# Forward pass mixing convolution, HGRN, MoBA, sparse attention and feed-forward layers

A Trainium2 kernel in Tile, and a series of changes to it. Each change is traced through the code, then its result is given.

The residual `h` stays in SBUF as `[P, KT, T]`, and each layer adds its output to it bank by bank through `add_res`. Weight chunks arrive by sync-queue DMA in `raw` tiles, are split into a rounded `hi` and a remainder `lo` by the scalar and vector engines, and are multiplied in three products per block. Layers are built from Python generators, so projection and attention heads, and in some layers the output projection, are interleaved in the order of the `next` calls. PSUM tiles come from the `wk` and `acc` tags, one bank each, and normalisation factors are applied after the projections. The framework derives waits from the accesses to each tile and hands a tag's slots on in the order of first writes.

## The inputs

The reference program's inputs, by name, type and shape:

~~~text
x: float32 [1, 256, 1024]
norm_mix: float32 [2, 1024]
norm_ffn: float32 [2, 1024]
hgrn_w_in: float32 [1, 1024, 4096]
hgrn_lb_logits: float32 [2, 1024]
hgrn_out_norm: float32 [1, 1024]
hgrn_w_out: float32 [1, 1024, 1024]
moba_w_in: float32 [1, 1024, 3072]
moba_w_out: float32 [1, 1024, 1024]
rel_bias_table: float32 [32, 8]
ffn_w13: float32 [2, 1024, 5632]
ffn_w2: float32 [2, 2816, 1024]
final_norm: float32 [1024]
ffn_norm_2: float32 [2, 2, 1024]
ffn_w_gate_up_2: float32 [2, 2, 1024, 5632]
ffn_w_down_2: float32 [2, 2, 2816, 1024]
mix_norm_2: float32 [2, 1024]
conv_w_in_2: float32 [1, 1024, 3072]
conv_w_2: float32 [1, 3, 1024]
conv_w_out_2: float32 [1, 1024, 1024]
kv_norm_2: float32 [1024]
kv_w_2: float32 [1024, 1536]
cmp_pos_2: float32 [2, 32, 64]
cmp_w1_2: float32 [2, 2048, 256]
cmp_b1_2: float32 [2, 256]
cmp_w2_2: float32 [2, 256, 64]
k_norm_2: float32 [3, 64]
nsa_w_qg_2: float32 [1, 1024, 1072]
q_norm_2: float32 [1, 64]
nsa_w_o_2: float32 [1, 1024, 1024]
~~~

## The kernel

This version passes the check below. Parts that the changes do not touch are left out, as marked.

~~~python
import math
from collections import deque
from contextlib import ExitStack
import numpy as np
import concourse.bass as bass
import concourse.tile as tile
from concourse import mybir
from concourse._compat import with_exitstack
F32 = mybir.dt.float32
F32R = mybir.dt.float32r
I32 = mybir.dt.int32
AF = mybir.ActivationFunctionType
ALU = mybir.AluOpType
AX = mybir.AxisListType
P = 128
T = 256
D = 1024
KT = D // P
DFF = 2816
NJ = DFF // P
EPS = 1e-6
NEG = -1e30
LB_MIN = 2.0 ** -60
HALF_W = 1072
RAW_BUFS = 4
SPLIT_BUFS = 7
TAIL = 3
HOLD = 1
LAG = 4
FFN1, FFN2 = ("ffn_w13", "ffn_w2"), ("ffn_w_gate_up_2", "ffn_w_down_2")
def chunk_in(name, idx, *cols):
    return ("in", name, idx, cols)
def chunk_out(name, idx, i):
    return ("out", name, idx, i)
def chunk_cmp(s, i):
    return ("cmp", s, i)
def both(c):
    return [(c, 0), (c, 1)]
# ... lines 39 to 49 left out
CMP_AT = {5 + 9 * s + i: (s, i) for s in range(2) for i in range(4)}
def plan_out(w, idx):
    return [(chunk_out(w, idx, i), s) for i in range(4) for s in range(2)]
# ... lines 53 to 61 left out
def plan_moba():
    seq = []
    for p in range(4):
        for part in (0, 1, 2):
            seq += both(chunk_in("moba_w_in", (0,), (part * D + p * 256, 256)))
    return seq + plan_out("moba_w_out", (0,))
def plan_kv():
    seq = []
    for s in range(6):
        seq += both(chunk_in("kv_w_2", (), (s * 256, 256)))
    return seq
def plan_nsa():
    seq = []
    for g in range(4):
        seq += both(chunk_in("nsa_w_qg_2", (0,), (g * 256, 256), (D + g * 12, 12)))
    return seq + plan_out("nsa_w_o_2", (0,))
# ... lines 78 to 85 left out
def chunk_width(c):
    return KT * sum(n for _, n in c[3]) if c[0] == "in" else 2 * D
def pack_chunk(c, inputs):
    if c[0] == "cmp":
        w = inputs["cmp_w1_2"][c[1]].reshape(2, 2, 8, 64, 256)[:, c[2]]
# ... lines 91 to 97 left out
def chunks_of(plan):
    seen = {}
    for c, _ in plan:
        seen.setdefault(c, len(seen))
    return list(seen)
# ... lines 103 to 112 left out
GAIN, N_GAIN = gain_slots()
def pack_gains(inputs):
    out = np.zeros((P, N_GAIN), np.float32)
    for (name, r), c in GAIN.items():
        out[:, c:c + KT] = inputs[name].reshape(-1, D)[r].reshape(KT, P).T
    return out
LEVELS = (64, 32, 16, 8, 4, 2, 1)
def level_sums():
    u = np.arange(P)[:, None]
    t = np.arange(P)[None, :]
    m = []
    for b in LEVELS:
        mid = t // (2 * b) * (2 * b) + b
        m.append(np.where(t >= mid, (u >= mid) & (u <= t), (u > t) & (u < mid)))
    m = m[:4] + [u > t] + m[4:] + [u <= t]
    return np.concatenate(m, axis=1).astype(np.float32)
def level_masks():
    s = np.arange(P)[:, None]
    c = np.arange(64)[None, :]
    return np.stack([(s // b) == 2 * (c // b) for b in LEVELS], axis=1).astype(np.int32)
def t5_onehot():
    import jax.numpy as jnp
    n = np.arange(T)
    nf = jnp.maximum(n, 16).astype(jnp.float32)
    large = 16 + (jnp.log(nf / 16) / math.log(1024 / 16) * 16).astype(jnp.int32)
    bucket = np.asarray(jnp.where(n < 16, n, jnp.minimum(large, 31)))
    out = np.zeros((33, 384), np.float32)
    for i in range(384):
        d = i - 127
        out[bucket[d] if 0 <= d < T else 32, i] = 1.0
    return out
def const_arrays(inputs):
    return {"ident": np.eye(P, dtype=np.float32), "lsum": level_sums(), "lmask": level_masks(),
            "onehot": np.concatenate([t5_onehot(), pack_rel(inputs)], axis=1), "nsa_c": pack_nsa(inputs), "cmp_b1": pack_cmp_b1(inputs),
            "nmask": nsa_masks()}
C_QN, C_KN, C_RV, C_POS, C_W2 = 0, 1, 4, 6, 38
N_C = 38 + 256
def pack_nsa(inputs):
    out = np.zeros((P, N_C), np.float32)
    dup = lambda v: np.concatenate([v, v])
    out[:, C_QN] = dup(inputs["q_norm_2"][0])
    for i in range(3):
        out[:, C_KN + i] = dup(inputs["k_norm_2"][i])
    out[:, C_RV] = np.arange(P) >= 31
    out[:, C_RV + 1] = 1.0
    pos = inputs["cmp_pos_2"].reshape(2, 2, 16, 64)
    out[:, C_POS:C_POS + 32] = pos.transpose(1, 3, 0, 2).reshape(P, 32)
    out[:, C_W2:] = inputs["cmp_w2_2"].reshape(2, 2, P, 64).transpose(2, 0, 1, 3).reshape(P, 256)
    return out
def pack_cmp_b1(inputs):
    return np.repeat(inputs["cmp_b1_2"].reshape(1, 512), P, axis=0)
def nsa_masks():
    t = np.arange(P)[:, None]
    causal = np.where(np.arange(P)[None, :] <= t, 0.0, NEG)
    n = np.arange(64)[None, :]
    cmp = [np.where((n < 15) & (16 * n + 31 <= t + P * i), 0.0, NEG) for i in range(2)]
    return np.concatenate([causal] + [c for c in cmp for _ in range(2)], axis=1).astype(np.float32)
def pack_rel(inputs):
    return np.concatenate([inputs["rel_bias_table"], np.full((1, 8), NEG, np.float32)], axis=0)
class Net:
    def __init__(self, ctx, tc, aps, plan):
# ... lines 174 to 179 left out
        pool = lambda n, b, **k: ctx.enter_context(tc.tile_pool(name=n, bufs=b, **k))
# ... lines 181 to 198 left out
    def e4(self):
        return self.wp.tile([P, 1024], F32, tag="e4", bufs=4, name=self.name("e4"))
    def z_tiles(self):
        zh = self.wp.tile([P, T], F32R, tag="zh", bufs=8, name=self.name("zh"))
        zl = self.wp.tile([P, T], F32R, tag="zl", bufs=8, name=self.name("zl"))
        return zh, zl
    def name(self, s):
        self.uid += 1
        return f"{s}_{self.uid}"
    def feed(self, limit=None, half=None):
        while self.n_dma < min(len(self.chunks), self.n_full + RAW_BUFS, limit or len(self.chunks)) or half:
            i = self.n_dma - (half or 0)
            w = chunk_width(self.chunks[i])
            if not half:
                t = self.raw.tile([P, 2 * HALF_W], F32, tag="raw", name=f"raw{i}")
                self.raws[self.chunks[i]] = t
                self.left[self.chunks[i]] = 2
                self.n_dma += 1
            t = self.raws[self.chunks[i]]
            c = slice(0, w) if half is None else slice(half * w // 2, (half + 1) * w // 2)
            o = self.offs[i]
            src = self.aps["wts"][o:o + P * w].rearrange("(p c) -> p c", p=P)
            self.nc.sync.dma_start(t[:, c], src[:, c])
            if half:
                return
    def split_one(self):
        c, s = self.plan[self.n_split]
        w = chunk_width(c) // 2
        src = self.raws[c][:, s * w:(s + 1) * w]
        hi = self.hip.tile([P, HALF_W], F32R, tag="hi", name=f"hi{self.n_split}")
        lo = self.lop.tile([P, HALF_W], F32R, tag="lo", name=f"lo{self.n_split}")
        self.nc.scalar.activation(hi[:, :w], src, AF.Copy)
        self.nc.vector.tensor_sub(lo[:, :w], src, hi[:, :w].bitcast(F32))
        self.ready.append(((c, s), hi, lo))
        self.n_split += 1
        self.left[c] -= 1
        if not self.left[c]:
            del self.raws[c]
            self.n_full += 1
        self.feed()
    def pump(self, n, hold=HOLD):
        while n and self.n_split < len(self.plan) and self.n_split < self.n_used + SPLIT_BUFS - hold:
            self.split_one()
            n -= 1
# ... lines 243 to 248 left out
    def used(self, n=1):
        self.n_used += n
    def setup(self):
        nc = self.nc
        self.ident = self.cp.tile([P, P], F32, name="ident")
        self.ones = self.cp.tile([P, 1], F32, name="ones")
        self.gains = self.cp.tile([P, N_GAIN], F32, name="gains")
        self.nhalf = self.cp.tile([P, 8], F32, name="nhalf")
        self.h = self.res.tile([P, KT, T], F32, name="h")
        x_t = self.aps["x_t"]
        nc.gpsimd.memset(self.ones, 1.0)
        nc.gpsimd.memset(self.nhalf, -0.5)
        warm = self.sp.tile([P, 1], F32, tag="warm", bufs=1, name="warm")
        nc.scalar.activation(warm, self.ones, AF.Square)
# ... lines 263 to 271 left out
    def g(self, name, r, k):
        c = GAIN[name, r] + k
        return self.gains[:, c:c + 1]
    def new_x(self):
        xh = self.res.tile([P, KT, T], F32R, tag="xh", name=self.name("xh"))
        xl = self.res.tile([P, KT, T], F32R, tag="xl", name=self.name("xl"))
        return xh, xl
    def split_x(self, x, gain, k):
# ... lines 280 to 282 left out
        self.nc.vector.scalar_tensor_tensor(xl[:, k, :], self.h[:, k, :], g, xh[:, k, :].bitcast(F32),
                                            ALU.mult, ALU.subtract)
    def split(self, hi, lo, src):
        self.nc.scalar.activation(hi, src, AF.Copy)
        self.nc.vector.tensor_sub(lo, src, hi.bitcast(F32))
class Norm:
    def __init__(self, net, gain, final=None):
        self.net, self.gain, self.final = net, gain, final
        if final:
            self.gain = net.cp.tile([P, KT], F32, name="gain2")
            a, b = GAIN[final], GAIN[gain]
            net.nc.vector.tensor_mul(self.gain, net.gains[:, a:a + KT], net.gains[:, b:b + KT])
        self.x = net.new_x()
        n = 2 if final else 1
        self.sq = [[net.e4() for _ in range(2)] for _ in range(n)]
    def bank(self, b):
        for k in (2 * b, 2 * b + 1):
            self.net.split_x(self.x, self.gain, k)
        self.squares(b)
    def squares(self, b):
        net, nc = self.net, self.net.nc
        hb = net.h[:, 2 * b:2 * b + 2, :]
        c = slice((b % 2) * 512, (b % 2) * 512 + 512)
        nc.scalar.activation(self.sq[0][b // 2][:, c], hb.rearrange("p m t -> p (m t)"), AF.Square)
        if b == 3:
            if self.final:
                for k in range(KT):
                    nc.scalar.activation(self.sq[1][k // 4][:, k % 4 * T:(k % 4 + 1) * T], net.h[:, k, :], AF.Square,
                                         scale=net.g(*self.final, k))
            for a, c in self.sq:
                nc.vector.tensor_add(a, a, c)
                nc.vector.tensor_add(a[:, :512], a[:, :512], a[:, 512:])
                nc.vector.tensor_add(a[:, :T], a[:, :T], a[:, T:512])
    def pe1(self):
        net, nc = self.net, self.net.nc
        if not self.final:
            self.r = net.token_rms(self.sq[0][0][:, :T])
            return
        self.r1 = net.token_rms(self.sq[0][0][:, :T])
        self.r = net.token_rms(self.sq[1][0][:, :T], r=self.r1)
    def pe2(self):
        net = self.net
        self.rbc = net.bcast_tokens(self.r)
        if self.final:
            rb1 = net.bcast_tokens(self.r1)
            for k in range(KT):
                net.nc.vector.scalar_tensor_tensor(net.h[:, k, :], net.h[:, k, :], net.g(*self.final, k),
                                                   rb1[:, 0, :], ALU.mult, ALU.mult)
def token_rms(net, sq, pool=None, r=None):
    nc = net.nc
    pool, tag = (pool, "wk") if pool else (net.acc, "acc")
    ps = pool.tile([P, 512], F32, tag=tag, name=net.name("st"))
    for i in range(2):
        nc.tensor.matmul(ps[:, i:i + 1], sq[:, i * P:(i + 1) * P], net.ones, start=i == 0, stop=i == 1,
                         skip_group_check=True)
    ms = net.sp.tile([P, 2], F32, tag="ms", name=net.name("ms"))
    out = net.sp.tile([P, 2], F32, tag="r", name=net.name("r"))
# ... lines 340 to 349 left out
def bcast_tokens(net, r, pool=None):
    nc = net.nc
    pool, tag = (pool, "wk") if pool else (net.acc, "acc")
    ps = pool.tile([P, 512], F32, tag=tag, name=net.name("rb"))
# ... lines 354 to 356 left out
    rbc = net.wp.tile([P, 2, T], F32, tag="rbc", name=net.name("rbc"))
# ... lines 358 to 361 left out
def proj_t(net, key, x, ncol=256):
    nc = net.nc
    xh, xl = x
    ps = net.wk.tile([P, 512], F32, tag="wk", name=net.name("pj"))
    for s in range(2):
        hi, lo = net.take((key, s))
        for kk in range(4):
            k = 4 * s + kk
            for m in range(2):
                c = kk * ncol + m * P
                o = ps[:, m * T:(m + 1) * T]
                for q, (a, b) in enumerate(((hi, xh), (hi, xl), (lo, xh))):
                    nc.tensor.matmul(o, a[:, c:c + P], b[:, k, :], start=(k == 0 and m == 0 and q == 0),
                                     stop=(k == KT - 1 and q == 2), skip_group_check=True)
        net.used()
        if s == 0:
            yield
    return ps
def proj_n(net, key, x, ncol=256, banks=1):
    nc = net.nc
    xh, xl = x
    ps = [net.wk.tile([P, 512], F32, tag="wk", name=net.name("pn")) for _ in range(banks)]
# ... lines 384 to 397 left out
class Down:
    def __init__(self, net, n):
        self.net, self.n = net, n
        self.ps = None
    def part(self, j, w, z, banks=range(4)):
        net, nc = self.net, self.net.nc
        if self.ps is None:
            self.ps = [net.acc.tile([P, 512], F32, tag="acc", name=net.name("dn")) for _ in range(4)]
        (hi, lo), (zh, zl) = w, z
        for b in banks:
            for m in range(2):
                c = (2 * b + m) * P
                o = self.ps[b][:, m * T:(m + 1) * T]
                for q, (a, x) in enumerate(((hi, zh), (hi, zl), (lo, zh))):
                    nc.tensor.matmul(o, a[:, c:c + P], x, start=(j == 0 and m == 0 and q == 0),
                                     stop=(j == self.n - 1 and q == 2), skip_group_check=True)
    def tail(self, rest, post):
        def pre(b):
            for j, w, z in rest[:-1]:
                self.part(j, w, z, (b,))
# ... lines 418 to 425 left out
def add_res(net, b, ps):
    h = net.h[:, 2 * b:2 * b + 2, :]
    net.nc.vector.tensor_add(h, ps.rearrange("p (m t) -> p m t", m=2), h)
def ffn(net, norm, w1, i1, w2, i2, post, scale=1.0, lag=LAG, side=None):
# ... lines 430 to 434 left out
    def evac(j):
        ps = banks.pop(j)
        t = net.wp.tile([P, 512], F32, tag="ft", name=net.name("ft"))
# ... lines 438 to 478 left out
def conv_mixer(net, norm, post):
    with net.tc.tile_pool(name="conv", bufs=2) as pool:
        yield from conv_body(net, norm, post, pool)
def conv_body(net, norm, post, pool):
# ... lines 483 to 485 left out
    for p in range(4):
        ps = {}
        for i, part in enumerate((1, 2, 0)):
# ... lines 489 to 495 left out
            if part == 2:
                rb = norm.rbc.rearrange("p m t -> p (m t)")
                c = pool.tile([P, 512], F32, tag="cc", name=net.name("cc"))
                v = pool.tile([P, 2, T + 2], F32, tag="cv", name=net.name("cv"))
# ... lines 500 to 505 left out
                o = pool.tile([P, 2, T], F32, tag="co", name=net.name("co"))
# ... lines 507 to 531 left out
def hgrn(net, norm, post):
    nc = net.nc
    with net.tc.tile_pool(name="hgrn", bufs=1) as hp:
        lsum = hp.tile([P, 9 * P], F32R, name="lsum")
        lmask = hp.tile([P, 7, 64], I32, name="lmask")
        nc.scalar.dma_start(lmask, net.aps["lmask"])
        lf = hp.tile([P, KT, T], F32, name="lf")
        st = lf.rearrange("p k t -> p (k t)")[:, :9 * P]
        nc.scalar.dma_start(st, net.aps["lsum"])
        nc.vector.tensor_copy(lsum, st)
        lg = [net.gains[:, GAIN["hgrn_lb_logits", r]:][:, :KT] for r in range(2)]
        mx = hp.tile([P, KT], F32, name="lmx")
        e0 = hp.tile([P, KT], F32, name="le0")
        e1 = hp.tile([P, KT], F32, name="le1")
        lb = hp.tile([P, KT], F32, name="lb")
        oml = hp.tile([P, KT], F32, name="oml")
        noml = hp.tile([P, KT], F32, name="noml")
# ... lines 549 to 556 left out
        nc.vector.tensor_scalar(lb, lb, LB_MIN, None, ALU.max)
        nc.vector.tensor_scalar(oml, lb, -1.0, 1.0, ALU.mult, ALU.add)
        nc.vector.tensor_scalar(noml, oml, -1.0, None, ALU.mult)
        hgain = hp.tile([P, KT], F32, name="hgain")
        nc.vector.tensor_scalar(hgain, net.gains[:, GAIN["hgrn_out_norm", 0]:][:, :KT], 0.5, None, ALU.mult)
        kk = hp.tile([P, KT, T], F32, name="kk")
        ssum = hp.tile([P, T], F32, name="ssum")
        q_t, og_t, inp_t, z = {}, {}, {}, {}
        rb = {}
        def r2(i):
            return norm.rbc[:, i, :].unsqueeze(1).to_broadcast([P, 2, T])
        def bank(ps):
            return ps.rearrange("p (m t) -> p m t", m=2)
        def forget(p, ps):
            s = lf[:, 2 * p:2 * p + 2, :]
            nc.vector.tensor_mul(s, bank(ps), r2(0))
            nc.scalar.activation(s, s, AF.Sigmoid)
        def gate_chunk(p):
            ps = yield from proj_t(net, chunk_in("hgrn_w_in", (0,), (D + p * 256, 256)), norm.x)
            net.pump(2)
            return ps
        def project():
            for p in range(4):
                if p == 0:
                    held = yield from gate_chunk(0)
                    norm.pe1()
                    yield
                    ps = yield from gate_chunk(1)
                    norm.pe2()
                    nc.vector.tensor_scalar(norm.rbc[:, 1, :], norm.rbc[:, 1, :], 0.5, None, ALU.mult)
                    forget(0, held)
                    forget(1, ps)
                    yield
                elif p == 2:
                    for pp in (2, 3):
                        ps = yield from gate_chunk(pp)
                        forget(pp, ps)
                        yield
                if p % 2 == 0:
                    for k in range(2 * p, 2 * p + 4):
                        nc.scalar.activation(kk[:, k, :], lf[:, k, :], AF.Identity, scale=noml[:, k:k + 1],
                                             bias=oml[:, k:k + 1])
                        nc.scalar.activation(lf[:, k, :], lf[:, k, :], AF.Ln, scale=oml[:, k:k + 1],
                                             bias=lb[:, k:k + 1])
                ps = yield from proj_t(net, chunk_in("hgrn_w_in", (0,), (p * 256, 256)), norm.x)
                x = net.wp.tile([P, 512], F32, tag="ft", name=net.name("hx"))
                q = hp.tile([P, 2, T], F32, tag="hq", bufs=2, name=net.name("hq"))
                nc.vector.tensor_mul(bank(x), bank(ps), r2(1))
                nc.scalar.activation(q, bank(x), AF.Tanh)
                net.pump(2)
                nc.vector.scalar_tensor_tensor(q, q, 1.0, bank(x), ALU.add, ALU.mult)
                q_t[p] = q
                yield
                ps, = yield from proj_n(net, chunk_in("hgrn_w_in", (0,), (2 * D + p * 256, 256)), norm.x)
                inp = hp.tile([P, 2, T], F32, tag="hin", bufs=2, name=net.name("hin"))
                for i in range(2):
                    nc.scalar.activation(inp[:, i, :], ps[:, i * T:(i + 1) * T], AF.Copy, scale=norm.r[:, i:i + 1])
                inp_t[p] = inp
                net.pump(2)
                yield
                ps = yield from proj_t(net, chunk_in("hgrn_w_in", (0,), (3 * D + p * 256, 256)), norm.x)
                og = hp.tile([P, 2, T], F32, tag="hog", bufs=2, name=net.name("hog"))
                nc.vector.tensor_mul(og, bank(ps), r2(1))
                nc.scalar.activation(og, og, AF.Tanh)
                net.pump(2)
                og_t[p] = og
                yield
        def head(h):
            p, m = h // 2, h % 2
            q = q_t[p]
            ps = net.wk.tile([P, 512], F32, tag="wk", name=net.name("lt"))
            for i in range(2):
                nc.tensor.transpose(ps[:, i * P:(i + 1) * P], lf[:, h, i * P:(i + 1) * P], net.ident)
            fh = hp.tile([P, T], F32R, tag="fh", bufs=2, name=net.name("fh"))
            fl = hp.tile([P, T], F32R, tag="fl", bufs=2, name=net.name("fl"))
            net.split(fh, fl, ps[:, :T])
            yield
            eq, ek = [], []
            for i in range(2):
                c = slice(i * P, (i + 1) * P)
                pe = [net.wk.tile([P, 512], F32, tag="wk", name=net.name("pe")) for _ in range(2)]
                for s, a in enumerate((0, 512 + i * P)):
# ... lines 639 to 652 left out
            sc = hp.tile([P, 3, P], F32, tag="hs", bufs=2, name=net.name("hs"))
            for i in range(2):
                c = slice(i * P, (i + 1) * P)
                pos = (0, 1, 2, 3, 5 - i, 6 - i, 7 - i)
                ps = [net.acc.tile([P, 512], F32, tag="acc", name=net.name("sc")) for _ in range(2)]
                ps = [x[:, j * P:(j + 1) * P] for x in ps for j in range(4)]
                nc.tensor.matmul(ps[0], kk[:, h, c], q[:, m, c], start=True, stop=True)
                for l in range(7):
                    nc.tensor.matmul(ps[1 + l], ek[i][:, pos[l], :], eq[i][:, pos[l], :], start=True, stop=True)
                o = sc[:, 2 * i, :]
                nc.vector.tensor_mul(o, ps[0], net.ident)
# ... lines 664 to 666 left out
                if i == 1:
                    pc = net.wk.tile([P, 512], F32, tag="wk", name=net.name("sx"))
                    nc.tensor.matmul(pc[:, :P], ek[0][:, 4, :], eq[1][:, 7, :], start=True, stop=True)
                    nc.scalar.activation(sc[:, 1, :], pc[:, :P], AF.Copy)
                yield
            og, inp = og_t[p], inp_t[p]
            po = net.wk.tile([P, 512], F32, tag="wk", name=net.name("ho"))
            c = slice(m * P, (m + 1) * P)
            nc.tensor.matmul(po[:, :T], inp[:, 0, c], sc[:, 0:2, :].rearrange("p a b -> p (a b)"), start=True, stop=False,
                             skip_group_check=True)
            nc.tensor.matmul(po[:, P:T], inp[:, 1, c], sc[:, 2, :], start=False, stop=True, skip_group_check=True)
            zf = hp.tile([P, T], F32, tag="hz", bufs=2, name=net.name("hz"))
            so = hp.tile([P, T], F32, tag="hso", bufs=2, name=net.name("hso"))
            nc.vector.scalar_tensor_tensor(zf, og[:, m, :], 1.0, po[:, :T], ALU.add, ALU.mult)
            nc.scalar.activation(so if h else ssum, po[:, :T], AF.Square)
            z[h] = net.z_tiles()
            hg = hgain[:, h:h + 1]
            nc.scalar.activation(z[h][0], zf, AF.Copy, scale=hg)
            nc.vector.scalar_tensor_tensor(z[h][1], zf, hg, z[h][0].bitcast(F32), ALU.mult, ALU.subtract)
            if h:
                nc.vector.tensor_add(ssum, ssum, so)
        main = project()
        live = []
        nxt = 0
        slot = start = 0
        busy = True
        while busy or live or nxt < KT:
            if busy:
# ... lines 695 to 701 left out
            yield
        ro = net.token_rms(ssum, net.wk)
        rbo = net.bcast_tokens(ro, net.wk)
        down = Down(net, KT)
        for k in range(KT - TAIL):
            w = net.take((chunk_out("hgrn_w_out", (0,), k // 2), k % 2))
            down.part(k, w, z.pop(k))
            net.used()
            net.pump(1)
        def scaled(b, ps):
            t = net.wp.tile([P, 512], F32, tag="ft", name=net.name("hr"))
            nc.vector.tensor_mul(t, ps, rbo.rearrange("p m t -> p (m t)"))
            post(b, t)
        last(net, down, KT - TAIL, "hgrn_w_out", (0,), z, scaled)
def moba_bias(net):
    nc = net.nc
    net.bias_d = net.dp.tile([8, 384], F32, name="bias_d")
    oh = net.wp.tile([P, 512], F32, tag="ft", name="onehot")[:33, :392]
    row = net.wp.tile([P, 512], F32, tag="ft", name="brow")[:8, :384]
    nc.scalar.dma_start(oh, net.aps["onehot"])
    ps = net.wk.tile([P, 512], F32, tag="wk", name="psb")
    nc.tensor.matmul(ps[:8, :384], oh[:, 384:], oh[:, :384], start=True, stop=True)
    nc.vector.tensor_copy(row, ps[:8, :384])
    nc.scalar.dma_start(net.bias_d, row)
def moba(net, norm, post):
    nc = net.nc
    scale = float(P) ** -0.5
    with net.tc.tile_pool(name="moba", bufs=1) as mp:
        hank = mp.tile([P, 8, T], F32, name="hank")
        bias = mp.tile([P, 8, T], F32, name="bias")
        nc.sync.dma_start(hank, bass.AP(tensor=net.bias_d.tensor, offset=net.bias_d.offset,
                                        ap=[[1, P], [384, 8], [1, T]]))
        nc.vector.tensor_copy(bias, hank[:, :, ::-1])
        q_t, k_t, v_t, z = {}, {}, {}, {}
        def r2(i):
            return norm.rbc[:, i, :].unsqueeze(1).to_broadcast([P, 2, T])
        def bank(ps):
            return ps.rearrange("p (m t) -> p m t", m=2)
        def project():
            for p in range(4):
                pq = yield from proj_t(net, chunk_in("moba_w_in", (0,), (p * 256, 256)), norm.x)
                net.pump(2)
                if p == 0:
                    norm.pe1()
                yield
                pk = yield from proj_t(net, chunk_in("moba_w_in", (0,), (D + p * 256, 256)), norm.x)
                if p == 0:
                    norm.pe2()
                    nc.vector.tensor_scalar(norm.rbc[:, 1, :], norm.rbc[:, 1, :], scale, None, ALU.mult)
                q = mp.tile([P, 2, T], F32, tag="mq", bufs=2, name=net.name("mq"))
                k = mp.tile([P, 2, T], F32, tag="mk", bufs=2, name=net.name("mk"))
                nc.vector.tensor_mul(q, bank(pq), r2(1))
                net.pump(1)
                nc.vector.tensor_mul(k, bank(pk), r2(0))
                net.pump(1)
                yield
                pv, = yield from proj_n(net, chunk_in("moba_w_in", (0,), (2 * D + p * 256, 256)), norm.x)
                v = mp.tile([P, 2, T], F32, tag="mv", bufs=2, name=net.name("mv"))
                for i in range(2):
                    nc.scalar.activation(v[:, i, :], pv[:, i * T:(i + 1) * T], AF.Copy, scale=norm.r[:, i:i + 1])
                q_t[p], k_t[p], v_t[p] = q, k, v
                net.pump(2)
                yield
        def head(h):
            p, m = h // 2, h % 2
            q, k, v = q_t[p], k_t[p], v_t[p]
            ps = net.acc.tile([P, 512], F32, tag="acc", name=net.name("ml"))
            sl = (slice(0, P), slice(P, 3 * P))
            nc.tensor.matmul(ps[:, sl[0]], q[:, m, 0:P], k[:, m, 0:P], start=True, stop=True, skip_group_check=True)
            nc.tensor.matmul(ps[:, sl[1]], q[:, m, P:T], k[:, m, :], start=True, stop=True, skip_group_check=True)
            x = mp.tile([P, 3 * P], F32, tag="mx", bufs=2, name=net.name("mx"))
            mx = net.sp.tile([P, 2], F32, tag="mmx", name=net.name("mmx"))
            sm = net.sp.tile([P, 2], F32, tag="msm", name=net.name("msm"))
            for i, bs in enumerate((bias[:, h, P:], bias[:, h, :])):
                nc.vector.tensor_tensor_reduce(x[:, sl[i]], ps[:, sl[i]], bs, 1.0, -3e38, ALU.add, ALU.max,
                                               mx[:, i:i + 1])
            nc.vector.tensor_scalar(mx, mx, -1.0, None, ALU.mult)
            for i in range(2):
                nc.scalar.activation(x[:, sl[i]], x[:, sl[i]], AF.Exp, bias=mx[:, i:i + 1], accum_out=sm[:, i:i + 1])
            net.pump(1)
            nc.vector.reciprocal(sm, sm)
            for i in range(2):
                nc.vector.tensor_scalar(x[:, sl[i]], x[:, sl[i]], sm[:, i:i + 1], None, ALU.mult)
            yield
            pt = net.wk.tile([P, 512], F32, tag="wk", name=net.name("mt"))
            for i in range(3):
                nc.tensor.transpose(pt[:, i * P:(i + 1) * P], x[:, i * P:(i + 1) * P], net.ident)
            xt = mp.tile([P, 3 * P], F32, tag="mxt", bufs=2, name=net.name("mxt"))
            nc.scalar.activation(xt, pt[:, :3 * P], AF.Copy)
            yield
            po = net.wk.tile([P, 512], F32, tag="wk", name=net.name("mo"))
            c = slice(m * P, (m + 1) * P)
            nc.tensor.matmul(po[:, :T], v[:, 0, c], xt[:, :T], start=True, stop=False, skip_group_check=True)
            nc.tensor.matmul(po[:, P:T], v[:, 1, c], xt[:, T:], start=False, stop=True, skip_group_check=True)
            z[h] = net.z_tiles()
            net.split(*z[h], po[:, :T])
# ... lines 798 to 812 left out
        for k in range(KT - TAIL):
            w = net.take((chunk_out("moba_w_out", (0,), k // 2), k % 2))
            down.part(k, w, z.pop(k))
            net.used()
            net.pump(1)
        last(net, down, KT - TAIL, "moba_w_out", (0,), z, post)
class Shared:
    def __init__(self, net, gain, norm):
        self.net, self.gain, self.norm = net, gain, norm
    def make(self):
        self.x = self.net.new_x()
        for k in range(KT):
            self.net.split_x(self.x, self.gain, k)
    def pe1(self):
        pass
    def pe2(self):
        self.r, self.rbc = self.norm.r, self.norm.rbc
class Sparse:
    def __init__(self, net, pool):
        self.net, self.pool = net, pool
        nc = net.nc
        self.c = pool.tile([P, N_C], F32, name="nsa_c")
        self.kbd = pool.tile([P, 2, 4, 2, T], F32, name="kbd")
        self.v = pool.tile([P, 2, 2, T], F32, name="v_sw")
        self.kcbd = pool.tile([P, 4, P], F32, name="kcbd")
        self.vcbd = pool.tile([P, 4, P], F32, name="vcbd")
        nc.scalar.dma_start(self.c, net.aps["nsa_c"])
        nc.gpsimd.memset(self.kbd[0:64, :, :, 1, :], 0.0)
        nc.gpsimd.memset(self.kbd[64:P, :, :, 0, :], 0.0)
        for t in (self.kcbd, self.vcbd):
            nc.gpsimd.memset(t[0:64, :, 64:P], 0.0)
            nc.gpsimd.memset(t[64:P, :, 0:64], 0.0)
        self.hq = pool.tile([P, 1], F32, name="hq")
        nc.vector.tensor_scalar(self.hq, self.col(C_QN), 0.125, None, ALU.mult)
    def col(self, i, n=1):
        return self.c[:, i:i + n]
    def head_scale(self, ps, rows, r):
        net, nc = self.net, self.net.nc
        ms = net.sp.tile([P, 8], F32, tag="hms", name=net.name("hms"))
        for i in range(rows):
            sq = net.wp.tile([P, T], F32, tag="ft", name=net.name("hsq"))
            if r is None:
                nc.scalar.activation(sq, ps[i], AF.Square)
            else:
                nc.scalar.activation(sq, ps[i], AF.Square, scale=r[:, i:i + 1])
            nc.vector.tensor_reduce(ms[:, 4 * i:4 * i + 4], sq.rearrange("p (g d) -> p g d", g=4), AX.X, ALU.add)
        n = 4 * rows
        nc.vector.tensor_scalar(ms[:, :n], ms[:, :n], 1.0 / 64, EPS, ALU.mult, ALU.add)
        nc.gpsimd.tensor_tensor(ms[:, :n], ms[:, :n], net.nhalf[:, :n], ALU.pow)
        if r is not None:
            for i in range(rows):
                nc.vector.tensor_scalar(ms[:, 4 * i:4 * i + 4], ms[:, 4 * i:4 * i + 4], r[:, i:i + 1], None, ALU.mult)
        return ms
    def scaled(self, out, ps, s):
        self.net.nc.vector.tensor_mul(out.rearrange("p (g d) -> p g d", g=4), ps.rearrange("p (g d) -> p g d", g=4),
                                      s.unsqueeze(2).to_broadcast([P, 4, 64]))
    def scaled2(self, out, ps, s):
        self.net.nc.vector.tensor_mul(
            out.rearrange("p (g u d) -> p g u d", g=4, u=2),
            ps.rearrange("p (g d) -> p g d", g=4).unsqueeze(2).to_broadcast([P, 4, 2, 64]),
            s.unsqueeze(2).unsqueeze(3).to_broadcast([P, 4, 2, 64]))
    def project(self, norm):
        net, nc = self.net, self.net.nc
        pool = self.tmp
        self.raw_kv = {}
        todo = []
        held = {}
        def raw_slot(s):
            t = net.wp.tile([P, 512], F32, tag="ft", name=f"rkv{s}").rearrange("p (m t) -> p m t", m=2)
            nc.vector.tensor_mul(t, held.pop(s).rearrange("p (m t) -> p m t", m=2),
                                 norm.rbc[:, 0, :].unsqueeze(1).to_broadcast([P, 2, T]))
            x = pool.tile([P, 4, T], F32, name=f"xkv{s}")
            for pr in range(2):
                for g in range(2):
                    nc.sync.dma_start(x[0:64, 2 * g + pr, :], t[pr * 64:pr * 64 + 64, g, :])
                    nc.sync.dma_start(x[64:P, 2 * g + pr, 0:240], t[pr * 64:pr * 64 + 64, g, 16:])
            self.raw_kv[s] = x
        for s in range(6):
            key = chunk_in("kv_w_2", (), (s * 256, 256))
            if s < 2:
                held[s] = yield from proj_t(net, key, norm.x)
            else:
                ps, = yield from proj_n(net, key, norm.x)
            net.pump(2)
            if s == 0:
                norm.pe1()
            elif s == 1:
                norm.pe2()
                raw_slot(0)
                raw_slot(1)
            elif s in (2, 4):
                ps = [ps[:, i * T:(i + 1) * T] for i in range(2)]
                ms = self.head_scale(ps, 2, norm.r)
                kn = net.e4().rearrange("p (i c) -> p i c", i=2)
                for i in range(2):
                    self.scaled2(kn[:, i, :], ps[i], ms[:, 4 * i:4 * i + 4])
                todo.append((s, kn))
            else:
                for i in range(2):
                    nc.scalar.activation(self.v[:, (s - 3) // 2, i, :], ps[:, i * T:(i + 1) * T], AF.Copy,
                                         scale=norm.r[:, i:i + 1])
                sk, kn = todo.pop()
                self.key_t(sk, kn)
            yield
    def key_t(self, s, kn):
        net, nc = self.net, self.net.nc
        br = (s - 2) // 2
        gain = self.col(C_KN + 1 + br)
        for i in range(2):
            ps = net.wk.tile([P, 512], F32, tag="wk", name=net.name("kt"))
            for g in range(4):
                nc.tensor.matmul(ps[:, g * P:(g + 1) * P], kn[:, i, g * P:(g + 1) * P], net.ident, start=g == 0, stop=g == 3,
                                 skip_group_check=True)
            c = slice(i * P, (i + 1) * P)
            ps = ps.rearrange("p (g t) -> p g t", g=4)
            nc.scalar.activation(self.kbd[0:64, br, :, 0, c], ps[0:64], AF.Copy, scale=gain[0:64])
            nc.vector.tensor_scalar(self.kbd[64:P, br, :, 1, c], ps[64:P], gain[64:P], None, ALU.mult)
    def compress(self):
        net, nc = self.net, self.net.nc
        b1 = self.tmp.tile([P, 512], F32, name="b1")
        nc.sync.dma_start(b1, net.aps["cmp_b1"])
        bh = self.tmp.tile([P, 1028], F32R, name="bh")
        bl = self.tmp.tile([P, 1028], F32R, name="bl")
        for t in (bh, bl):
            nc.gpsimd.memset(t[:, 960:].bitcast(F32), 0.0)
        for s in range(2):
# ... lines 939 to 947 left out
            ph = net.wk.tile([P, 512], F32, tag="wk", name=f"ph{s}")
# ... lines 949 to 959 left out
            hh = net.wp.tile([P, 512], F32, tag="ft", name=f"hh{s}")
# ... lines 961 to 971 left out
            pt = net.wk.tile([P, 512], F32, tag="wk", name=f"pg{s}")
# ... lines 973 to 982 left out
            pc = net.wk.tile([P, 512], F32, tag="wk", name=f"pc{s}")
# ... lines 984 to 996 left out
            pt = net.wk.tile([P, 512], F32, tag="wk", name="pkc")
# ... lines 998 to 1005 left out
    def attend(self, norm, post):
# ... lines 1007 to 1009 left out
        masks = pool.tile([P, 384], F32R, name="masks")
        nc.vector.tensor_copy(masks, st[:, :384])
        identr = pool.tile([P, P], F32R, name="identr")
# ... lines 1013 to 1015 left out
        def queries(g):
# ... lines 1017 to 1019 left out
            if g == 0:
                norm.pe1()
                self.rh = net.sp.tile([P, 2], F32, tag="rh", name="rh")
                nc.vector.tensor_scalar(self.rh, norm.r, 0.5, None, ALU.mult)
            gt = pool.tile([P, 2, 12], F32, tag="gt", bufs=2, name=f"gt{g}")
# ... lines 1025 to 1029 left out
            qn = pool.tile([P, 2, T], F32, tag="qn", bufs=1, name=f"qn{g}")
# ... lines 1031 to 1033 left out
            pt = net.wk.tile([P, 512], F32, tag="wk", name=f"pqt{g}")
# ... lines 1035 to 1037 left out
            qt = pool.tile([P, 2, T], F32, tag="qt", bufs=2, name=f"qt{g}")
# ... lines 1039 to 1041 left out
        def pair(i):
            g, pr = i // 2, i % 2
            q = q_t[g][:, pr, :]
            pa, pb, pc, pd = [net.acc.tile([P, 512], F32, tag="acc", name=net.name("nl")) for _ in range(4)]
# ... lines 1046 to 1057 left out
            mx = net.sp.tile([P, 12], F32, tag="nmx", name=net.name("nmx"))
            sm = net.sp.tile([P, 12], F32, tag="nsm", name=net.name("nsm"))
# ... lines 1060 to 1069 left out
            cf = net.sp.tile([P, 12], F32, tag="ncf", name=net.name("ncf"))
# ... lines 1071 to 1083 left out
            ya = pool.tile([P, 1024], F32, tag="ya", name=net.name("ya"))
            yb = pool.tile([P, 768], F32, tag="yb", name=net.name("yb"))
            for j in range(2):
                pt = net.wk.tile([P, 512], F32, tag="wk", name=net.name("nt"))
                for u in range(2):
                    b = 2 * j + u
                    nc.tensor.transpose(pt[:, u * T:u * T + P], xa[:, b * P:(b + 1) * P], net.ident)
                    nc.tensor.transpose(pt[:, u * T + P:(u + 1) * T], xb[:, b * T:b * T + P], net.ident)
                (nc.scalar.copy if j else nc.vector.tensor_copy)(ya[:, j * 512:(j + 1) * 512], pt)
            pt = net.wk.tile([P, 512], F32, tag="wk", name=net.name("nt"))
            for b in range(4):
                nc.tensor.transpose(pt[:, b * P:(b + 1) * P], xb[:, b * T + P:(b + 1) * T], net.ident)
            nc.vector.tensor_copy(yb[:, :512], pt)
            pt = net.wk.tile([P, 512], F32, tag="wk", name=net.name("nt"))
            for t in range(2):
                nc.tensor.transpose(pt[:, t * P:(t + 1) * P], xa[:, 512 + t * P:512 + (t + 1) * P], net.ident)
            nc.scalar.copy(yb[:, 512:], pt[:, :T])
            yield
            po = net.wk.tile([P, 512], F32, tag="wk", name=net.name("no"))
            mm(po[:, :T], self.vcbd[:, g, :], yb[:, 512:], True, False)
            for br in range(2):
                v = [self.v[:, br, t, g * 64:(g + 1) * 64] for t in range(2)]
                for u in range(2):
                    b = 2 * br + u
                    mm(po[u * 64:u * 64 + 64, :T], v[0], ya[:, b * T:(b + 1) * T], False, False)
                for u in range(2):
                    b = 2 * br + u
                    mm(po[u * 64:u * 64 + 64, P:T], v[1], yb[:, b * P:(b + 1) * P], False, br == 1)
            z[i] = net.z_tiles()
            net.split(*z[i], po[:, :T])
            net.pump(1)
        qs = [queries(g) for g in range(4)]
        ps = [pair(i) for i in range(8)]
        down = Down(net, KT)
        def go(g):
            next(g, 0)
        def out(k):
            w = net.take((chunk_out("nsa_w_o_2", (0,), k // 2), k % 2))
            down.part(k, w, z.pop(k))
            net.used()
            net.pump(1)
        for g in (qs[0], qs[0], qs[1], qs[0], qs[1], ps[0], qs[1], qs[2], ps[1], ps[0], qs[2], ps[2], ps[0], ps[1],
                  qs[2], qs[3], ps[3], ps[1], ps[2], qs[3], ps[4], ps[2], ps[3], qs[3], ps[5], ps[3], ps[4], ps[6],
                  ps[4], ps[5], ps[7], ps[5], ps[6], ps[6]):
            go(g)
        out(0)
        go(ps[7])
# ... lines 1131 to 1135 left out
def sparse_block(net, sp, norm, post):
    w1, w2 = FFN2
    nxt = {}
    def mid(b, ps):
        if b == 0:
            nxt["n"] = Norm(net, ("mix_norm_2", 1))
        add_res(net, b, ps)
        nxt["n"].bank(b)
    with net.tc.tile_pool(name="nsa_tmp", bufs=1) as sp.tmp:
# ... lines 1145 to 1150 left out
        def along(j):
            if j >= 5:
                next(side, 0)
# ... lines 1154 to 1157 left out
    with net.tc.tile_pool(name="nsa_att", bufs=1) as sp.pool:
# ... lines 1159 to 1166 left out
def kernel_body(ctx: ExitStack, tc: tile.TileContext, aps, out: bass.AP):
# ... lines 1168 to 1172 left out
        def post(b, ps):
            if b == 0:
                box.append(Norm(net, *norm_args))
            add_res(net, b, ps)
            box[0].bank(b)
        return box, post
    def layer(f, *args, post, **kw):
        for _ in f(net, *args, post, **kw):
            pass
    def feed_forward(norm, w, i, scale, post):
        layer(ffn, norm, w[0], i, w[1], i, post=post, scale=scale)
    n = Norm(net, ("norm_mix", 0))
# ... lines 1185 to 1204 left out
    with tc.tile_pool(name="nsa", bufs=1) as pool:
# ... lines 1206 to 1210 left out
    def finish(b, ps):
        add_res(net, b, ps)
        nc.sync.dma_start(out[:, 2 * b:2 * b + 2, :], net.h[:, 2 * b:2 * b + 2, :])
    feed_forward(box[0], FFN2, (1, 1), 0.5, finish)
def kernel(**inputs):
# ... lines 1216 to 1225 left out
    aps = {n: nc.dram_tensor(n, a.shape, mybir.dt.from_np(a.dtype), kind="ExternalInput").ap()
           for n, a in arrays.items()}
    out = nc.dram_tensor("out_0_dram", (P, KT, T), F32, kind="ExternalOutput").ap()
# ... lines 1229 to 1234 left out
~~~

## The check

Each version is built for the chip and then run in the instruction-level simulator with its race detector on. The run must end, and the outputs must be finite and agree with the reference within bounds. A version can fail by a data race (a PSUM bank conflict among them), a semaphore race, a deadlock, NaN or inf, wrong values, a read of memory that it has not written, or a refusal by the build. The simulator fills memory that was never written with NaN and refuses most reads of bytes that still belong to an earlier tile. Tile gives a tile its slot at its first write; tiles of one tag take their slots in the order in which the code first writes them, while other ready work may be reordered; a deadlock over slots is found when the kernel is built.

## Change 1, to the kernel above

~~~diff
--- before.py
+++ after.py
@@ -143,7 +143,7 @@
     return out
 def const_arrays(inputs):
     return {"ident": np.eye(P, dtype=np.float32), "lsum": level_sums(), "lmask": level_masks(),
-            "onehot": np.concatenate([t5_onehot(), pack_rel(inputs)], axis=1), "nsa_c": pack_nsa(inputs), "cmp_b1": pack_cmp_b1(inputs),
+            "onehot": t5_onehot(), "rel": pack_rel(inputs), "nsa_c": pack_nsa(inputs), "cmp_b1": pack_cmp_b1(inputs),
             "nmask": nsa_masks()}
 C_QN, C_KN, C_RV, C_POS, C_W2 = 0, 1, 4, 6, 38
 N_C = 38 + 256
@@ -236,7 +236,7 @@
             del self.raws[c]
             self.n_full += 1
         self.feed()
-    def pump(self, n, hold=HOLD):
+    def pump(self, n, hold=1):
         while n and self.n_split < len(self.plan) and self.n_split < self.n_used + SPLIT_BUFS - hold:
             self.split_one()
             n -= 1
@@ -304,11 +304,12 @@
         hb = net.h[:, 2 * b:2 * b + 2, :]
         c = slice((b % 2) * 512, (b % 2) * 512 + 512)
         nc.scalar.activation(self.sq[0][b // 2][:, c], hb.rearrange("p m t -> p (m t)"), AF.Square)
+        if self.final:
+            for m in range(2):
+                c = slice((b % 2) * 512 + m * T, (b % 2) * 512 + (m + 1) * T)
+                nc.scalar.activation(self.sq[1][b // 2][:, c], hb[:, m, :], AF.Square,
+                                     scale=net.g(*self.final, 2 * b + m))
         if b == 3:
-            if self.final:
-                for k in range(KT):
-                    nc.scalar.activation(self.sq[1][k // 4][:, k % 4 * T:(k % 4 + 1) * T], net.h[:, k, :], AF.Square,
-                                         scale=net.g(*self.final, k))
             for a, c in self.sq:
                 nc.vector.tensor_add(a, a, c)
                 nc.vector.tensor_add(a[:, :512], a[:, :512], a[:, 512:])
@@ -619,6 +620,7 @@
                 nc.vector.tensor_mul(og, bank(ps), r2(1))
                 nc.scalar.activation(og, og, AF.Tanh)
                 net.pump(2)
+                nc.vector.tensor_scalar(og, og, 0.5, 0.5, ALU.mult, ALU.add)
                 og_t[p] = og
                 yield
         def head(h):
@@ -677,12 +679,11 @@
             nc.tensor.matmul(po[:, P:T], inp[:, 1, c], sc[:, 2, :], start=False, stop=True, skip_group_check=True)
             zf = hp.tile([P, T], F32, tag="hz", bufs=2, name=net.name("hz"))
             so = hp.tile([P, T], F32, tag="hso", bufs=2, name=net.name("hso"))
-            nc.vector.scalar_tensor_tensor(zf, og[:, m, :], 1.0, po[:, :T], ALU.add, ALU.mult)
+            nc.vector.scalar_tensor_tensor(zf, po[:, :T], net.g("hgrn_out_norm", 0, h), og[:, m, :],
+                                           ALU.mult, ALU.mult)
             nc.scalar.activation(so if h else ssum, po[:, :T], AF.Square)
             z[h] = net.z_tiles()
-            hg = hgain[:, h:h + 1]
-            nc.scalar.activation(z[h][0], zf, AF.Copy, scale=hg)
-            nc.vector.scalar_tensor_tensor(z[h][1], zf, hg, z[h][0].bitcast(F32), ALU.mult, ALU.subtract)
+            net.split(*z[h], zf)
             if h:
                 nc.vector.tensor_add(ssum, ssum, so)
         main = project()
@@ -716,13 +717,16 @@
 def moba_bias(net):
     nc = net.nc
     net.bias_d = net.dp.tile([8, 384], F32, name="bias_d")
-    oh = net.wp.tile([P, 512], F32, tag="ft", name="onehot")[:33, :392]
-    row = net.wp.tile([P, 512], F32, tag="ft", name="brow")[:8, :384]
-    nc.scalar.dma_start(oh, net.aps["onehot"])
-    ps = net.wk.tile([P, 512], F32, tag="wk", name="psb")
-    nc.tensor.matmul(ps[:8, :384], oh[:, 384:], oh[:, :384], start=True, stop=True)
-    nc.vector.tensor_copy(row, ps[:8, :384])
-    nc.scalar.dma_start(net.bias_d, row)
+    with net.tc.tile_pool(name="bias0", bufs=1) as pool:
+        rel = pool.tile([33, 8], F32, name="rel")
+        oh = pool.tile([33, 384], F32, name="oh")
+        nc.scalar.dma_start(rel, net.aps["rel"])
+        nc.scalar.dma_start(oh, net.aps["onehot"])
+        ps = net.wk.tile([P, 512], F32, tag="wk", name="psb")
+        nc.tensor.matmul(ps[:8, :384], rel, oh, start=True, stop=True)
+        row = pool.tile([8, 384], F32, name="brow")
+        nc.vector.tensor_copy(row, ps[:8, :384])
+        nc.scalar.dma_start(net.bias_d, row)
 def moba(net, norm, post):
     nc = net.nc
     scale = float(P) ** -0.5
~~~

The change loads `rel` and `onehot` separately into a new `bias0` pool, takes the final norm's second squares bank by bank, and moves the 0.5 and the `hgrn_out_norm` gain from `hgain` into `og` and `zf`. Two things are to be checked: whether each half of `self.sq[1]` is fully written before the `b == 3` additions, and whether `zf` carries sigmoid gate and gain exactly once.

For each `b`, `squares(b)` now writes columns `(b % 2) * 512 + m * T` onward of `self.sq[1][b // 2]`, for `m` 0 and 1, from `hb[:, m, :]` with gain column `2 * b + m`. Banks 0 and 1 fill the first 1024-column tile and banks 2 and 3 the second, so eight 256-column blocks are each written once. In `post`, `add_res(net, b, ps)` precedes `box[0].bank(b)`, so the squared block already holds the residual. Bank 3's activations stand above the additions, and the additions wait for all writers of the tiles they read.

`norm.rbc[:, 1, :]` was halved, so `Tanh` yields tanh(u/2), and the added line makes 0.5·tanh(u/2) + 0.5, which is sigmoid(u), before `og_t[p] = og`. Then `zf` is `po` times `net.g("hgrn_out_norm", 0, h)` times `og`, and `net.split(*z[h], zf)` adds no factor: gate once, gain once.

The bias product still contracts 33 rows, `rel` `[33, 8]` against `oh` `[33, 384]`, into `ps[:8, :384]`.

Verdict: it passes the check.

Result: the version passed the check.

## Change 2, on top of change 1

This one passes the check and is taken as given; later changes start from it.

~~~diff
--- before.py
+++ after.py
@@ -25,8 +25,7 @@
 RAW_BUFS = 4
 SPLIT_BUFS = 7
 TAIL = 3
-HOLD = 1
-LAG = 4
+LAG = 3
 FFN1, FFN2 = ("ffn_w13", "ffn_w2"), ("ffn_w_gate_up_2", "ffn_w_down_2")
 def chunk_in(name, idx, *cols):
     return ("in", name, idx, cols)
@@ -558,8 +557,6 @@
         nc.vector.tensor_scalar(lb, lb, LB_MIN, None, ALU.max)
         nc.vector.tensor_scalar(oml, lb, -1.0, 1.0, ALU.mult, ALU.add)
         nc.vector.tensor_scalar(noml, oml, -1.0, None, ALU.mult)
-        hgain = hp.tile([P, KT], F32, name="hgain")
-        nc.vector.tensor_scalar(hgain, net.gains[:, GAIN["hgrn_out_norm", 0]:][:, :KT], 0.5, None, ALU.mult)
         kk = hp.tile([P, KT, T], F32, name="kk")
         ssum = hp.tile([P, T], F32, name="ssum")
         q_t, og_t, inp_t, z = {}, {}, {}, {}
@@ -595,8 +592,8 @@
                         yield
                 if p % 2 == 0:
                     for k in range(2 * p, 2 * p + 4):
-                        nc.scalar.activation(kk[:, k, :], lf[:, k, :], AF.Identity, scale=noml[:, k:k + 1],
-                                             bias=oml[:, k:k + 1])
+                        nc.vector.tensor_scalar(kk[:, k, :], lf[:, k, :], noml[:, k:k + 1], oml[:, k:k + 1],
+                                                ALU.mult, ALU.add)
                         nc.scalar.activation(lf[:, k, :], lf[:, k, :], AF.Ln, scale=oml[:, k:k + 1],
                                              bias=lb[:, k:k + 1])
                 ps = yield from proj_t(net, chunk_in("hgrn_w_in", (0,), (p * 256, 256)), norm.x)
@@ -837,12 +834,13 @@
         nc = net.nc
         self.c = pool.tile([P, N_C], F32, name="nsa_c")
         self.kbd = pool.tile([P, 2, 4, 2, T], F32, name="kbd")
-        self.v = pool.tile([P, 2, 2, T], F32, name="v_sw")
+        self.vpad = pool.tile([P, 2, 2, 9, 64], F32, name="vpad")
         self.kcbd = pool.tile([P, 4, P], F32, name="kcbd")
         self.vcbd = pool.tile([P, 4, P], F32, name="vcbd")
         nc.scalar.dma_start(self.c, net.aps["nsa_c"])
         nc.gpsimd.memset(self.kbd[0:64, :, :, 1, :], 0.0)
         nc.gpsimd.memset(self.kbd[64:P, :, :, 0, :], 0.0)
+        nc.gpsimd.memset(self.vpad[:, :, :, 0::2, :], 0.0)
         for t in (self.kcbd, self.vcbd):
             nc.gpsimd.memset(t[0:64, :, 64:P], 0.0)
             nc.gpsimd.memset(t[64:P, :, 0:64], 0.0)
@@ -888,8 +886,8 @@
             x = pool.tile([P, 4, T], F32, name=f"xkv{s}")
             for pr in range(2):
                 for g in range(2):
-                    nc.sync.dma_start(x[0:64, 2 * g + pr, :], t[pr * 64:pr * 64 + 64, g, :])
-                    nc.sync.dma_start(x[64:P, 2 * g + pr, 0:240], t[pr * 64:pr * 64 + 64, g, 16:])
+                    nc.gpsimd.dma_start(x[0:64, 2 * g + pr, :], t[pr * 64:pr * 64 + 64, g, :])
+                    nc.gpsimd.dma_start(x[64:P, 2 * g + pr, 0:240], t[pr * 64:pr * 64 + 64, g, 16:])
             self.raw_kv[s] = x
         for s in range(6):
             key = chunk_in("kv_w_2", (), (s * 256, 256))
@@ -913,8 +911,9 @@
                 todo.append((s, kn))
             else:
                 for i in range(2):
-                    nc.scalar.activation(self.v[:, (s - 3) // 2, i, :], ps[:, i * T:(i + 1) * T], AF.Copy,
-                                         scale=norm.r[:, i:i + 1])
+                    nc.scalar.activation(self.vpad[:, (s - 3) // 2, i, 1::2, :],
+                                         ps[:, i * T:(i + 1) * T].rearrange("p (g d) -> p g d", g=4),
+                                         AF.Copy, scale=norm.r[:, i:i + 1])
                 sk, kn = todo.pop()
                 self.key_t(sk, kn)
             yield
@@ -1104,15 +1103,12 @@
             nc.scalar.copy(yb[:, 512:], pt[:, :T])
             yield
             po = net.wk.tile([P, 512], F32, tag="wk", name=net.name("no"))
-            mm(po[:, :T], self.vcbd[:, g, :], yb[:, 512:], True, False)
-            for br in range(2):
-                v = [self.v[:, br, t, g * 64:(g + 1) * 64] for t in range(2)]
-                for u in range(2):
-                    b = 2 * br + u
-                    mm(po[u * 64:u * 64 + 64, :T], v[0], ya[:, b * T:(b + 1) * T], False, False)
-                for u in range(2):
-                    b = 2 * br + u
-                    mm(po[u * 64:u * 64 + 64, P:T], v[1], yb[:, b * P:(b + 1) * P], False, br == 1)
+            for b in range(4):
+                br, c = b // 2, 2 * g + 1 - b % 2
+                v = [self.vpad[:, br, t, c:c + 2, :].rearrange("p a d -> p (a d)") for t in range(2)]
+                mm(po[:, :T], v[0], ya[:, b * T:(b + 1) * T], b == 0, False)
+                mm(po[:, P:T], v[1], yb[:, b * P:(b + 1) * P], False, False)
+            mm(po[:, :T], self.vcbd[:, g, :], yb[:, 512:], False, True)
             z[i] = net.z_tiles()
             net.split(*z[i], po[:, :T])
             net.pump(1)
~~~

## Change 3, on top of change 2

~~~diff
--- before.py
+++ after.py
@@ -617,7 +617,6 @@
                 nc.vector.tensor_mul(og, bank(ps), r2(1))
                 nc.scalar.activation(og, og, AF.Tanh)
                 net.pump(2)
-                nc.vector.tensor_scalar(og, og, 0.5, 0.5, ALU.mult, ALU.add)
                 og_t[p] = og
                 yield
         def head(h):
~~~

The change removes the `tensor_scalar` in `project` of `hgrn` that follows the `Tanh` and rewrites `og` as half of itself plus one half. Two things are to be checked: whether the `og` tile published in `og_t[p]` is complete before `head` reads it, and whether the product of `po`, the `hgrn_out_norm` gain and `og` in `zf` equals the intended gated output.

`og` is written by `nc.vector.tensor_mul(og, bank(ps), r2(1))` and rewritten in place by the `Tanh` activation. `og_t[p] = og` comes after both, and `head` takes the tile from `og_t[p]`. Its reads are therefore traced after the `Tanh`, and the framework makes the vector engine wait for that scalar write. The tile is complete when read.

`r2(1)` broadcasts `norm.rbc[:, 1, :]`, which was multiplied by 0.5, so the finished `og` is tanh(u/2). The gate needed is sigmoid(u) = 0.5·tanh(u/2) + 0.5. `zf` multiplies `po[:, :T]` by `net.g("hgrn_out_norm", 0, h)` and by `og[:, m, :]`, both with `ALU.mult`; no operand adds one or halves. `net.split(*z[h], zf)` then only separates `zf` into two parts.

With the removed line gone, nothing between `Tanh` and `zf` turns tanh into sigmoid. At u = 0 the head's output becomes 0 in place of half of `po` times the gain; at u = −2 the factor is about −0.76 in place of 0.12. Negative gates flip the sign, and the values come out wrong.

Verdict: it gives wrong values.

Result: the version gave wrong values.

~~~text
output 0 (1, 256, 1024): relative error 1.326e+00 (under 2e-2 is asked for); farthest at (0, 152, 351): 24.942527770996094 for -43.566925048828125
~~~

## Change 4, on top of change 2

~~~diff
--- before.py
+++ after.py
@@ -840,7 +840,6 @@
         nc.scalar.dma_start(self.c, net.aps["nsa_c"])
         nc.gpsimd.memset(self.kbd[0:64, :, :, 1, :], 0.0)
         nc.gpsimd.memset(self.kbd[64:P, :, :, 0, :], 0.0)
-        nc.gpsimd.memset(self.vpad[:, :, :, 0::2, :], 0.0)
         for t in (self.kcbd, self.vcbd):
             nc.gpsimd.memset(t[0:64, :, 64:P], 0.0)
             nc.gpsimd.memset(t[64:P, :, 0:64], 0.0)
@@ -886,8 +885,8 @@
             x = pool.tile([P, 4, T], F32, name=f"xkv{s}")
             for pr in range(2):
                 for g in range(2):
-                    nc.gpsimd.dma_start(x[0:64, 2 * g + pr, :], t[pr * 64:pr * 64 + 64, g, :])
-                    nc.gpsimd.dma_start(x[64:P, 2 * g + pr, 0:240], t[pr * 64:pr * 64 + 64, g, 16:])
+                    nc.sync.dma_start(x[0:64, 2 * g + pr, :], t[pr * 64:pr * 64 + 64, g, :])
+                    nc.sync.dma_start(x[64:P, 2 * g + pr, 0:240], t[pr * 64:pr * 64 + 64, g, 16:])
             self.raw_kv[s] = x
         for s in range(6):
             key = chunk_in("kv_w_2", (), (s * 256, 256))
~~~

The change removes the gpsimd memset of the even blocks of `vpad` and issues the copies into `xkv` from the sync queue instead of gpsimd. Two things are to be checked: whether the copies into `x` wait for the write of `t` and finish before `raw_kv` is read, and whether every block of `vpad` that the `po` matmuls read has been written with the value they need.

`raw_slot` writes `t` with a vector `tensor_mul`, then issues eight copies from slices of `t` into `x`. They are plain same-dtype copies, which either queue may carry. The framework makes the sync queue wait for the `tensor_mul` before the first copy, and any later reader of the tile stored in `self.raw_kv[s]` waits for the copies' full completion. The queue change keeps that order.

`vpad` has nine blocks in its fourth dimension. The activation in `project` writes `1::2`, blocks 1, 3, 5 and 7. The removed memset covered `0::2`, blocks 0, 2, 4, 6 and 8, and supplied their zeros. The `po` matmuls take `c:c + 2`, always one odd block and one even neighbour. In the third step of `pair(0)`, `g` is 0 and `b` is 0, so `c` is 1: the slice is blocks 1 and 2, and block 2 has no write.

That first matmul reads 64 of its 128 stationary columns from bytes this tile never wrote. The simulator refuses the read where those bytes still belong to an earlier tile. A chip would be harmed too: stale contents would be multiplied by `ya` and added to the other half of `po`.

Verdict: it reads memory that it has not written, or goes out of bounds.

Result: the version read memory that it had not written, or went out of bounds.

~~~text
RuntimeError: Attempt to read data for sbuf tensor vpad_11020 (id: 1244) accessed memory that's potentially conflicting with
  - mq_382_4917 (line 752, id: 565)
~~~

## Change 5, on top of change 2

~~~diff
--- before.py
+++ after.py
@@ -1122,9 +1122,9 @@
             down.part(k, w, z.pop(k))
             net.used()
             net.pump(1)
-        for g in (qs[0], qs[0], qs[1], qs[0], qs[1], ps[0], qs[1], qs[2], ps[1], ps[0], qs[2], ps[2], ps[0], ps[1],
-                  qs[2], qs[3], ps[3], ps[1], ps[2], qs[3], ps[4], ps[2], ps[3], qs[3], ps[5], ps[3], ps[4], ps[6],
-                  ps[4], ps[5], ps[7], ps[5], ps[6], ps[6]):
+        for g in (qs[0], qs[0], qs[1], qs[0], qs[1], ps[0], qs[1], qs[2], ps[1], ps[0], qs[2], ps[2], ps[1], ps[0],
+                  qs[2], qs[3], ps[3], ps[2], ps[1], qs[3], ps[4], ps[3], ps[2], qs[3], ps[5], ps[4], ps[3], ps[6],
+                  ps[5], ps[4], ps[7], ps[6], ps[5], ps[6]):
             go(g)
         out(0)
         go(ps[7])
~~~

The change reorders the schedule in `attend` so that, for most neighbouring pairs, the later pair's second step is issued before the earlier pair's third. Two things are to be checked: whether the slots of `ya`, `yb` and the `wk` tag can be released and granted in the new order of first writes, and whether each `z[i]` is produced before `out` takes it.

The step of `pair` that ends at the printed `yield` writes `ya` and `yb` from four `nt` tiles of tag `wk`; the last step reads both into `po`, also `wk`. The pool `nsa_att` has `bufs=1`, so `ya` and `yb` have one slot each. PSUM has 8 banks by the Trainium skill's PSUM page, and `pa, pb, pc, pd` need four for `acc`, leaving `wk` at most four.

The new list runs `ps[2], ps[1], ps[0]`: pair 1's second step precedes pair 0's third. Pair 1's transposes fill four `nt` tiles. Their copies into `ya` and `yb` need the slots of pair 0's tiles, which are released only after pair 0's `po` matmuls. That `po` is first written after the four `nt` tiles, so it queues behind them in `wk`. No `nt` tile is freed until its copy has run, the copies wait for `ya` and `yb`, and those wait for `po`: the circle closes.

For `z`, the list calls pairs 0 to 6 three times each, so `z[0]` exists in Python before `out(0)`. The build nevertheless finds the deadlock over slots.

Verdict: it deadlocks.

Result: the version deadlocked.

~~~text
DeadlockException: Deadlock detected!
Tile hi467_16652 (needed by I-16654, InstActivation from kernel.py::229) is waiting for a slot of tag 'hi' of pool 'hi' (bufs=7); all of that tag's slots are held by hi460_16251, hi461_16330, hi462_16392, hi463_16396, hi464_16455, hi465_16505, hi466_16578.
Tile raw237_16656 (needed by I-16657, InstDMACopy from kernel.py::220) is waiting for a slot of tag 'raw' of pool 'raw' (bufs=4); all of that tag's slots are held by raw233_16196, raw234_16334, raw235_16400, raw236_16509.
Tile no_994_16491 (needed by I-16492, InstMatmult from kernel.py::1050) is waiting for a slot of tag 'wk' of pool 'wk' (bufs=4); all of that tag's slots are held by nt_990_16469, nt_991_16475, nt_992_16481, nt_993_16487.
[cut]
~~~
